# A change to a kernel

A Trainium2 kernel in Tile. Each change is traced through the code before it is run; then its result is given, and at the end why.

## The inputs

From the reference program:

~~~python
D_MODEL = 1024
BATCH = 1
SEQ = 256
DEPTH = 1
EPS = 1e-6
MLA_HEADS = 8
MLA_NOPE = 64
MLA_ROPE = 32
MLA_V = 64
MLA_QK = MLA_NOPE + MLA_ROPE
MLA_Q_LORA = 384
MLA_KV_LORA = 256
ROPE_THETA = 10000.0
Q_BLOCK = 128
GDN_HEADS = 8
GDN_DK = 64
GDN_DV = 64
CONV_WIDTH = 4
CHUNK = 64
MLA_OUT = MLA_HEADS * MLA_V
GDN_OUT = GDN_HEADS * GDN_DV
D_MIX = MLA_OUT + GDN_OUT
IN_SIZES = (MLA_Q_LORA, MLA_KV_LORA, MLA_ROPE,
            GDN_HEADS * GDN_DK, GDN_HEADS * GDN_DK, GDN_HEADS * GDN_DV,
            GDN_HEADS * GDN_DV, GDN_HEADS, GDN_HEADS)
IN_DIM = sum(IN_SIZES)
CONV_CH = 2 * GDN_HEADS * GDN_DK + GDN_HEADS * GDN_DV
N_EXPERTS = 32
TOP_K = 4
D_EXPERT = D_MODEL
SWIGLU_ALPHA = 1.702
SWIGLU_LIMIT = 7.0
EXPERT_BLOCK = 256
kernel_name = 'hybrid_mla_gdn_moe_adaln_block'
~~~

The reference program's inputs, by name, type and shape:

~~~text
x: float32 [1, 256, 1024]
c: float32 [1, 1024]
positions: int32 [1, 256]
ada_w: float32 [1, 1024, 6144]
ada_b: float32 [1, 6144]
norm1_g: float32 [1, 1024]
w_in: float32 [1, 1024, 2736]
q_norm_g: float32 [1, 384]
w_q_b: float32 [1, 384, 768]
kv_norm_g: float32 [1, 256]
w_kv_b: float32 [1, 256, 1024]
mla_out_g: float32 [1, 512]
conv_w: float32 [1, 4, 1536]
A_log: float32 [1, 8]
dt_bias: float32 [1, 8]
gdn_norm_g: float32 [1, 64]
w_out: float32 [1, 1024, 1024]
norm2_g: float32 [1, 1024]
router_w: float32 [1, 1024, 32]
router_b: float32 [1, 32]
w_gate_up: float32 [1, 32, 1024, 2048]
b_gate_up: float32 [1, 32, 2048]
w_down: float32 [1, 32, 1024, 1024]
b_down: float32 [1, 32, 1024]
final_g: float32 [1024]
~~~

## The kernel

This version passes the check below. Parts that the changes do not touch are left out, as marked.

~~~python
import numpy as np
from contextlib import ExitStack
import concourse.bass as bass
import concourse.tile as tile
from concourse import mybir
from concourse._compat import with_exitstack
F32 = mybir.dt.float32
F32R = mybir.dt.float32r
I32 = mybir.dt.int32
BF16 = mybir.dt.bfloat16
AF = mybir.ActivationFunctionType
OP = mybir.AluOpType
AX = mybir.AxisListType
PSUM = bass.MemoryType.PSUM
D = 1024
T = 256
EPS = 1e-6
NE = 32
CAP = 64
BIG = 3.0e38
_COLS = {}
_n = 0
# ... lines 23 to 29 left out
NCONST = _n
# ... lines 31 to 33 left out
    def put(name, a):
        lo, hi = _COLS[name]
        c[:, lo:hi] = a.reshape(128, hi - lo)
# ... lines 37 to 105 left out
class Arena:
    def __init__(self):
        self.holes = []
    def add(self, t, cols):
        self.holes.append((t, 0, cols))
    def alloc(self, n, low=False):
        fit = [h for h in self.holes if h[2] - h[1] >= n]
        if not fit:
            raise MemoryError(f"{n} of {sorted(h[1:] for h in self.holes)}")
        t, lo, hi = min(fit, key=lambda h: h[2] - h[1] if not low else h[1])
        at = lo if low else hi - n
        self.holes.remove((t, lo, hi))
        for h in ((t, lo, at), (t, at + n, hi)):
            if h[2] > h[1]:
                self.holes.append(h)
        return Buf(t, at, n)
    def free(self, *bufs):
        for b in bufs:
            t, lo, hi = b.t, b.at, b.at + b.n
            for h in list(self.holes):
                if h[0] is t and h[2] == lo:
                    lo = h[1]
                    self.holes.remove(h)
                elif h[0] is t and h[1] == hi:
                    hi = h[2]
                    self.holes.remove(h)
            self.holes.append((t, lo, hi))
    def room(self, n):
        return sum((h[2] - h[1]) // n for h in self.holes)
class Buf:
    def __init__(self, t, at, n):
        self.t, self.at, self.n = t, at, n
        self.ap = t[:, at:at + n]
    def __getitem__(self, k):
        return self.ap[k]
    def r(self, *a, **k):
        return self.ap.rearrange(*a, **k)
class Rot:
    def __init__(self, mem, n, bufs):
        self.b = [mem.alloc(n) for _ in range(bufs)]
        self.mem, self.i = mem, 0
    def __call__(self):
        self.i += 1
        return self.b[self.i % len(self.b)].ap
    def free(self):
        self.mem.free(*self.b)
ARENA = 34816
NSLOT = 6
NSMALL = 4062
STATIC = 2
GWAYS = [(0, "P"), (1, "A"), (2, "P"), (3, "A")]
ITEMS = [(r, 0) for r in (0, 1, 6, 7, 8, 9)]
_rest = [r for r in range(10, NE)]
for _r in (2, 3, 4, 5):
    ITEMS += [(_r, 0), (_r, 1)] + [(r, 0) for r in _rest[:5]]
    _rest = _rest[5:]
ITEMS += [(r, 0) for r in _rest]
def plan_chunks():
    use = []
    def add(kind, n):
        use.extend(c for c in ((kind, ITEMS[n][0], k) for k in range(8 if kind == "gu" else 4)) if c not in use)
    for n in range(len(ITEMS) + 1):
        if n < len(ITEMS):
            add("gu", n)
        if n:
            add("dn", n - 1)
    return use
@with_exitstack
def tile_hybrid_layer(ctx: ExitStack, tc: tile.TileContext, A, out: bass.AP, dbg=None, stop=None):
    nc = tc.nc
    dbg = dbg or {}
    def dump(name, t):
        if name in dbg:
            nc.gpsimd.dma_start(dbg[name], t)
    cst = ctx.enter_context(tc.tile_pool(name="cst", bufs=1))
    slots = ctx.enter_context(tc.tile_pool(name="slots", bufs=1))
    ps = ctx.enter_context(tc.tile_pool(name="ps", bufs=1, space=PSUM)).tile([128, 4096], F32, name="ps")
    mem = Arena()
    mem.add(cst.tile([128, ARENA], F32, name="arena"), ARENA)
    al, fr = mem.alloc, mem.free
    def bank(i, n=1):
        return ps[:, 512 * i:512 * (i + n)]
    class Banks:
        def __init__(self, *ids):
            self.ids, self.i = ids, 0
        def __call__(self, name=None):
            self.i += 1
            return bank(self.ids[(self.i - 1) % len(self.ids)])
    smalls = cst.tile([128, NSMALL], F32, name="smalls")
    used = [0]
    def sm(name, n):
        at = used[0]
        used[0] += n
        assert used[0] <= NSMALL
        return smalls[:, at:at + n]
    def c3(name, *shape):
        ap = sm(name, int(np.prod(shape)))
        if len(shape) == 1:
            return ap
        if len(shape) == 2:
            return ap.rearrange("p (a b) -> p a b", a=shape[0])
        return ap.rearrange("p (a b c) -> p a b c", a=shape[0], b=shape[1])
    def bcast_row(ap, n):
        return bass.AP(tensor=ap.tensor, offset=ap.offset, ap=[[0, 128], [1, n]])
    def bc(ap, *shape):
        return ap.to_broadcast([ap.shape[0]] + list(shape))
    V, S, PE, G = nc.vector, nc.scalar, nc.tensor, nc.gpsimd
# ... lines 213 to 215 left out
    def XA(*a, **k):
        if not table:
            return S.activation(*a, **k)
        with tc.issue_after(table[-1].ins):
            return S.activation(*a, **k)
    def rstd(dst, src, scale):
        XA(dst, src, AF.Ln, bias=eps_t, scale=scale)
        XA(dst, dst, AF.Exp, scale=-0.5)
    last_hi = [None]
    def f32(ap):
        return ap.bitcast(F32)
    def mm3(o, a, b, start, stop):
        PE.matmul(o, a[0], b[0], start=start, stop=False, skip_group_check=True)
        PE.matmul(o, a[0], b[1], start=False, stop=False, skip_group_check=True)
        PE.matmul(o, a[1], b[0], start=False, stop=stop, skip_group_check=True)
    def split(hi, lo, src, eng=None):
        last_hi[0] = S.activation(hi, src, AF.Copy)
        (eng or V).tensor_tensor(lo, src, f32(hi), op=OP.subtract)
    cT = sm("cT", 8)
    nc.sync.dma_start(cT, A["c"])
    posi = cst.tile([128, T], I32, name="posi")
    nc.scalar.dma_start(posi, bcast_row(A["positions"], T))
    K = cst.tile([128, NCONST], F32, name="K")
    nc.scalar.dma_start(K[:, 0:129], A["consts"][:, 0:129])
    early = sm("early", 1137)
# ... lines 241 to 249 left out
    GR = [(0, 1), (1, 1), (2, 2), (4, 2), (6, 2)]
# ... lines 251 to 270 left out
    def kc(name):
        lo, hi = _COLS[name]
        return K[:, lo:hi]
# ... lines 274 to 276 left out
    ones = sm("ones", 128)
# ... lines 278 to 285 left out
    def sigm(dst, src):
        XA(dst, src, AF.Exp, scale=-1.0)
        XA(dst, dst, AF.Ln, bias=1.0)
        XA(dst, dst, AF.Exp, scale=-1.0)
# ... lines 290 to 292 left out
    ss1, r1, cs = sm("ss1", 2), sm("r1", 2), sm("cs", 8)
# ... lines 294 to 302 left out
    def rotary():
        V.tensor_copy(kk, posi)
        V.tensor_scalar(ang, kk, kc("freq"), None, op0=OP.mult)
        MAGIC = 12582912.0
        V.tensor_scalar(kk, ang, 0.15915494309189535, MAGIC, op0=OP.mult, op1=OP.add)
        V.tensor_scalar(kk, kk, MAGIC, None, op0=OP.subtract)
# ... lines 309 to 337 left out
    FS = [slots.tile([128, 2048], F32R, name=f"fs{i}", tag=f"slot{i}") for i in range(NSLOT)]
    hH = FS[0].rearrange("p (k t) -> p k t", k=8)
    hL = FS[1].rearrange("p (k t) -> p k t", k=8)
    turn = [0]
    def wslot():
        turn[0] += 1
        return FS[2 + turn[0] % (NSLOT - 2)]
# ... lines 345 to 409 left out
    def load_vz(s, b):
        for w, a in zip(b, range(2)):
            nc.sync.dma_start(w.rearrange("p (k n) -> p k n", k=4),
                              A["w_in"][a * 512:(a + 1) * 512, 1712 + s * 512:2224 + s * 512].rearrange("(k p) n -> p k n", p=128))
        return b
# ... lines 415 to 423 left out
    def conv(ac, src, m):
        S.activation(ac, src, AF.Identity, scale=cwc[:, 3, m:m + 1])
        for s in (1, 2, 3):
            V.scalar_tensor_tensor(ac[:, s:256], src[:, 0:256 - s], cwc[:, 3 - s, m:m + 1], ac[:, s:256], op0=OP.mult, op1=OP.add)
    QNb = al(2048)
    QN = QNb.r("p (m s t) -> p m s t", m=4, s=2)
# ... lines 430 to 463 left out
    V.tensor_scalar(rq, rq, 0.125, None, op0=OP.mult)
# ... lines 465 to 471 left out
    V.tensor_tensor(e2, e2, e1, op=OP.min)
# ... lines 473 to 475 left out
    XA(beta, bv, AF.Exp, scale=-1.0)
    V.tensor_scalar(beta, beta, 1.0, None, op0=OP.add)
    V.reciprocal(beta, beta)
    XA(e2, e2, AF.Ln, bias=1.0)
    V.scalar_tensor_tensor(e2, e1, 0.0, e2, op0=OP.max, op1=OP.add)
# ... lines 481 to 487 left out
    V.tensor_tensor(bhf, bhf, kk2, op=OP.mult)
# ... lines 489 to 506 left out
    def pair():
        b = al(1024)
        return b, [b[:, 0:512], b[:, 512:1024]]
    def h8(ap):
        return ap.rearrange("p (h i) -> p h i", h=8)
    def over(ap):
        return ap[:, None, :].to_broadcast([128, 8, 64])
    def along(ap, n=8):
        return ap[:, :, None].to_broadcast([ap.shape[0], n, 64])
# ... lines 516 to 520 left out
        PE.matmul(p, lt, dM[t], start=True, stop=True)
        XA(decI[t], p, AF.Exp)
        V.tensor_tensor(h8(decI[t]), h8(decI[t]), over(le64), op=OP.mult)
# ... lines 524 to 538 left out
            def m4(ap):
                return ap[:, cl].rearrange("p (m i) -> p m i", m=4)
# ... lines 541 to 547 left out
    VC = VCb.r("p (m t) -> p m t", m=4)
    pv = [bank(4), bank(5)]
    for m in range(4):
        for k in range(8):
            PE.matmul(pv[m // 2][:, (m % 2) * 256:(m % 2) * 256 + 256],
                      vw[k // 4][:, (k % 4) * 512 + m * 128:(k % 4) * 512 + m * 128 + 128], hT[:, k], start=k == 0, stop=k == 7)
    fr(*vwb)
    zw = load_vz(1, [slots.tile([128, 2048], F32, name=f"zs{i}", tag=f"slot{i}") for i in (2, 3)])
    sl = c3("sl", 2, 2)
    tm2 = Rot(mem, 512, 2)
    for t in range(2):
        sq = tm2()
        S.activation(sq[:, 0:384], lat[:, t, 0:384], AF.Square, accum_out=sl[:, t, 0:1])
        sq = tm2()
        S.activation(sq[:, 0:256], lat[:, t, 384:640], AF.Square, accum_out=sl[:, t, 1:2])
    rstd(sl[:, :, 0], sl[:, :, 0], 1.0 / 384)
    rstd(sl[:, :, 1], sl[:, :, 1], 1.0 / 256)
    for t in range(2):
        S.activation(lat[:, t, 0:384], lat[:, t, 0:384], AF.Identity, scale=sl[:, t, 0:1])
        S.activation(lat[:, t, 384:640], lat[:, t, 384:640], AF.Identity, scale=sl[:, t, 1:2])
    lTb = al(1280)
    lT = lTb.r("p (k t) -> p k t", k=5)
    for k in range(5):
        p = M2()
        for t in range(2):
            PE.transpose(p[:, t * 128:(t + 1) * 128], lat[:, t, k * 128:(k + 1) * 128], ident)
        col = qgc[:, k:k + 1] if k < 3 else kgc[:, k - 3:k - 2]
        S.activation(lT[:, k], p[:, 0:256], AF.Identity, scale=col)
    gslot = [slots.tile([128, 2048], F32, name=f"gs{i}", tag=f"slot{i}") for i in range(NSLOT - 2, NSLOT)]
    cols = c3("cols", 3, 8)
    gt1c, sh2c, G2c = cols[:, 0], cols[:, 1], cols[:, 2]
    accs = [al(1024), al(1024)]
    def gemv(pair):
        for k in range(8):
            for s, (v, way) in enumerate(pair):
                b, acc = gslot[s][:, k % 2 * 1024:k % 2 * 1024 + 1024], accs[s].ap
                nc.sync.dma_start(b, A["ada_w"][k * 128:(k + 1) * 128, (2 + v) * 1024:(3 + v) * 1024])
                if way == "P":
                    for j in range(4):
                        PE.matmul(bank(3)[32 * j:32 * j + 32, 0:256], bc(cs[:, k:k + 1], 32), b[:, 256 * j:256 * j + 256],
                                  start=k == 0, stop=k == 7, tile_position=(0, 32 * j))
                elif way == "A":
                    S.activation(b if k else acc, b, AF.Copy, scale=cs[:, k:k + 1])
                    if k:
                        G.tensor_tensor(acc, acc, b, op=OP.add)
                elif k:
                    V.scalar_tensor_tensor(acc, b, cs[:, k:k + 1], acc, op0=OP.mult, op1=OP.add)
                else:
                    V.tensor_scalar(acc, b, cs[:, k:k + 1], None, op0=OP.mult)
        for s, (v, way) in enumerate(pair):
            p, acc = bank(3), accs[s]
            if way == "P":
                S.activation(acc[:, 0:256], p[:, 0:256], AF.Copy)
            if v == 3:
                return s
            if way == "P":
                for i in range(2):
                    PE.transpose(p[:, 256 + i * 128:384 + i * 128], acc[:, i * 128:(i + 1) * 128], ident)
                o = p[:, 256:512:32].rearrange("p (i j) -> p j i", i=2)
            else:
                for m in range(8):
                    PE.matmul(p[:, m:m + 1], acc[:, m * 128:(m + 1) * 128], ones[:, 0:1], start=True, stop=True)
                o = p[:, 0:8].rearrange("p (j i) -> p j i", j=4)
            V.tensor_tensor(cols[:, v].rearrange("p (j i) -> p j i", j=4), o,
                            abc[:, 16 + 8 * v:24 + 8 * v].rearrange("p (j i) -> p j i", j=4), op=OP.add)
    gemv(GWAYS[0:2])
    g16 = "p (g i) -> p g i"
    MDb, TTb, TNb = al(512), al(512), al(512)
    PPb = MDb
    T64b, T64 = pair()
    V.memset(T64b.ap, 0.0)
    MT16, T16 = MTb.r(g16, g=16), T64b.r(g16, g=16)
    for r in range(4):
        rs, cl = slice(32 * r, 32 * r + 32), slice(32 * (r % 2), 32 * (r % 2) + 32)
        for t in range(2):
            hs = slice(8 * t, 8 * t + 8)
            if r % 2:
                S.activation(MDb.r(g16, g=16)[rs, hs], MT16[rs, hs, cl], AF.Copy)
            else:
                V.tensor_copy(MDb.r(g16, g=16)[rs, hs], MT16[rs, hs, cl])
    XXb, off = al(1024), al(512)
    X0b, X1b = Buf(XXb.t, XXb.at, 512), Buf(XXb.t, XXb.at + 512, 512)
    gi = "p (g h i) -> p i h g"
    V.tensor_tensor(X0b.r(g16, g=16), MDb.r(g16, g=16), kc("neg16")[:, None, :].to_broadcast([128, 16, 32]), op=OP.mult)
    G.tensor_tensor(off.r(g16, g=16), MDb.r(g16, g=16), kc("lev16")[:, None, :].to_broadcast([128, 16, 32]), op=OP.mult)
# ... lines 633 to 647 left out
    def diag(o, a, b, t):
        for h in range(8):
            for r in range(4):
                rs, cl = slice(32 * r, 32 * r + 32), slice(256 * t + 32 * h, 256 * t + 32 * h + 32)
                PE.matmul(o[rs, 32 * h:32 * h + 32], a[rs, cl], b[rs, cl], start=True, stop=True, tile_position=(32 * r, 32 * r))
# ... lines 653 to 699 left out
    with tc.issue_after(inv16.ins):
        for t in range(2):
# ... lines 702 to 711 left out
            for q in range(2):
                V.tensor_tensor(Kt[t].rearrange("p (q m d) -> p q m d", q=2, m=4)[:, q],
                                p.rearrange("p (m q d) -> p q m d", m=4, q=2)[:, q],
                                along(etail[:, t, q * 4:q * 4 + 4], 4), op=OP.mult)
    fr(VCb)
    pz2 = [bank(6), bank(7)]
    cH, cL = hH, hL
    zb = al(1024)
    z = zb.r("p (t n) -> p t n", t=2)
    for t in range(2):
        for k in range(8):
            PE.matmul(pz2[t], hT[:, k, t * 128:t * 128 + 128], zw[k // 4][:, (k % 4) * 512:(k % 4) * 512 + 512], start=k == 0, stop=k == 7)
    with tc.issue_after(inv16.ins):
        for t in range(2):
            sg = tv()
            sigm(sg, pz2[t])
            V.tensor_mul(z[:, t], pz2[t], sg)
            G.tensor_tensor(z[:, t].rearrange("p (h d) -> p h d", h=8), z[:, t].rearrange("p (h d) -> p h d", h=8),
                            gg[:, None, :].to_broadcast([128, 8, 64]), op=OP.mult)
    gacc = accs[gemv(GWAYS[2:4])]
    V.scalar_tensor_tensor(G2c, G2c, 1.0, n2c, op0=OP.add, op1=OP.mult)
    rw2 = c3("rw2", 8, NE)
    V.tensor_tensor(rw2, rw, G2c[:, :, None].to_broadcast([128, 8, NE]), op=OP.mult)
    p = bank(3)
    for k in range(8):
        PE.matmul(p[:, 0:NE], bc(sh2c[:, k:k + 1], 128), rw[:, k], start=k == 0, stop=k == 7)
    V.tensor_tensor(rb, rb, p[:, 0:NE], op=OP.add)
    TE = MT
    for t in range(2):
        V.tensor_tensor(h8(TE[t]), h8(T64[t]), along(neg_eg[:, t]), op=OP.mult)
# ... lines 742 to 745 left out
    for n in range(4):
        t, c = divmod(n, 2)
        r = slice(c * 64, c * 64 + 64)
        if n:
            pks = [bank(0), bank(1)]
            for s in range(2):
                for m in range(4):
# ... lines 753 to 756 left out
            V.tensor_copy(kS[r, 0:256], pks[0][r, 0:256])
            S.activation(kS[r, 256:512], pks[1][r, 0:256], AF.Copy)
            for q in range(2):
                V.tensor_tensor(og[t][r, q * 256:(q + 1) * 256].rearrange("p (m i) -> p m i", m=4),
                                pks[q][r, 256:512].rearrange("p (m i) -> p m i", m=4),
                                along(eg[r, t, q * 4:q * 4 + 4], 4), op=OP.mult)
        pu = bank(2)
        for i in range(8):
            cl = slice(i * 64, i * 64 + 64)
            PE.matmul(pu[r, cl], T64[t][r, cl], Vt[t][r, cl], start=True, stop=not n)
            if n:
                PE.matmul(pu[r, cl], TE[t][r, cl], kS[r, cl], start=False, stop=True)
        V.tensor_tensor(h8(vn[t][r]), h8(pu[r]), along(bhf[r, t]), op=OP.mult)
        if n < 3:
            pkv = bank(0)
            for m in range(4):
                for q in range(2):
# ... lines 774 to 798 left out
        def rope(p):
            tm = tm2()
            raw, tm = tm[:, 0:256], tm[:, 256:512]
            S.activation(raw, p[:, 0:256], AF.Copy)
            PE.matmul(p[:, 256:512], kc("rot"), raw, start=True, stop=True)
            V.tensor_mul(raw, raw, cosT)
            V.tensor_mul(tm, p[:, 256:512], sinT)
            return raw, tm
# ... lines 807 to 812 left out
        for i, eng in enumerate((V, G)):
# ... lines 814 to 835 left out
    wob = {}
    fr(hTb)
    wob[2] = al(2048)
    fr(latb, lTb, rtb, csb, wqb_b, wkv_b)
    for k in (3, 0, 1):
        wob[k] = al(2048)
# ... lines 842 to 862 left out
    SC = 96.0 ** -0.5
# ... lines 864 to 867 left out
    sr = Rot(mem, 512, 3)
    ptr = Rot(mem, 512, 2)
    for t in range(2):
        L = 128 * (t + 1)
        for m in range(4):
# ... lines 873 to 881 left out
            for q in range(2):
                XA(s[:, q], pss[:, q], AF.Exp, bias=mx[:, q:q + 1], scale=SC, accum_out=su[:, q:q + 1])
            V.reciprocal(su, su)
            for q in range(2):
                V.tensor_scalar(s[:, q], s[:, q], su[:, q:q + 1], None, op0=OP.mult)
            p = bank(6)
            for q in range(2):
                for b in range(t + 1):
                    PE.transpose(p[:, q * L + b * 128:q * L + b * 128 + 128], s[:, q, b * 128:(b + 1) * 128], ident)
            pt = ptr()[:, 0:2 * L]
            S.activation(pt, p[:, 0:2 * L], AF.Copy)
            po = bank(7)[:, m * 128:(m + 1) * 128]
            for q in range(2):
                h = 2 * m + q
# ... lines 896 to 898 left out
            V.tensor_copy(oT[:, m, t * 128:(t + 1) * 128], po)
    pms = bank(4)[:, 0:256]
    for m in range(4):
        sq = tm2()
        S.activation(sq[:, 0:256], oT[:, m], AF.Square)
        PE.matmul(pms, ones, sq[:, 0:256], start=m == 0, stop=m == 3)
    rm = tm2()[:, 0:256]
    rstd(rm, pms, 1.0 / 512)
    for m in range(4):
        V.scalar_tensor_tensor(oT[:, m], oT[:, m], ogc[:, m:m + 1], rm, op0=OP.mult, op1=OP.mult)
        split(cH[:, m], cL[:, m], oT[:, m])
    pmx = [bank(0), bank(1), bank(2), bank(3)]
    def mix(dc):
        return pmx[dc // 2][:, (dc % 2) * 256:(dc % 2) * 256 + 256]
    wsp = {}
    for i in range(2, NSLOT):
        FS[i] = slots.tile([128, 2048], F32R, name=f"fw{i}", tag=f"slot{i}")
    for k in (4, 5, 6, 7, 0, 1, 2, 3):
        w = wslot()
        split(w[:, 0:1024], w[:, 1024:2048], wob[k // 2][:, (k % 2) * 1024:(k % 2) * 1024 + 1024], G)
        wsp[k] = (w[:, 0:1024], w[:, 1024:2048])
        if k > 3:
            for dc in range(8):
                c = slice(dc * 128, dc * 128 + 128)
                mm3(mix(dc), (wsp[k][0][:, c], wsp[k][1][:, c]), (cH[:, k], cL[:, k]), k == 4 and dc % 2 == 0, False)
    fr(*wob.values())
    x2T = xT
    pl, pq2 = bank(4), bank(5)
    for dc in range(8):
        c = slice(dc * 128, dc * 128 + 128)
        for k in range(4):
            mm3(mix(dc), (wsp[k][0][:, c], wsp[k][1][:, c]), (cH[:, k], cL[:, k]), False, k == 3)
        V.scalar_tensor_tensor(x2T[:, dc], mix(dc), gt1c[:, dc:dc + 1], x2T[:, dc], op0=OP.mult, op1=OP.add)
        sq = t2()[:, 0:256]
        S.activation(sq, x2T[:, dc], AF.Square)
        j = dc % 4
        js = slice(32 * j, 32 * j + 32)
        PE.matmul(pl[js, 0:256], rw2[:, dc], x2T[:, dc], start=dc < 4, stop=dc > 3, tile_position=(0, 32 * j))
        PE.matmul(pq2[js, 0:256], ones[:, 0:32], sq, start=dc < 4, stop=dc > 3, tile_position=(0, 32 * j))
    plS, pqS = t2()[:, 0:256], t2()[:, 0:256]
    S.activation(plS, pl[:, 0:256], AF.Copy)
    V.tensor_copy(pqS, pq2[:, 0:256])
    p = bank(6)
    for t in range(2):
        PE.matmul(p[:, 64 + t:65 + t], pqS[:, t * 128:(t + 1) * 128], kc("rep4")[:, 0:1], start=True, stop=True)
        routed = PE.matmul(p[:, t * NE:(t + 1) * NE], plS[:, t * 128:(t + 1) * 128], kc("rep4"), start=True, stop=True)
    r2 = sm("r2", 2)
    rstd(r2, p[:, 64:66], 1.0 / D)
    lg, l2, M, W = c3("lg", 2, NE), c3("l2", 2, NE), c3("M", 2, NE), c3("W", 2, NE)
    for t in range(2):
        V.scalar_tensor_tensor(lg[:, t], p[:, t * NE:(t + 1) * NE], r2[:, t:t + 1], rb, op0=OP.mult, op1=OP.add)
    bd, gt2, g2b = early[:, 0:1024], K[:, 129:641], al(1024)
    nc.sync.dma_start(bd[NE:2 * NE], A["b_down"])
    nc.sync.dma_start(g2b.ap, bcast_row(A["gt2_b"], D))
    p = bank(7)
    for b in range(2):
        PE.matmul(p, ones, gacc[:, b * 512:(b + 1) * 512], start=True, stop=True)
        V.tensor_tensor(g2b[:, b * 512:(b + 1) * 512], g2b[:, b * 512:(b + 1) * 512], p, op=OP.add)
        G.tensor_copy(gt2[b * 64:b * 64 + 64], g2b[b * 64:b * 64 + 64, b * 512:(b + 1) * 512])
    G.tensor_tensor(bd[NE:2 * NE], bd[NE:2 * NE], g2b[NE:2 * NE], op=OP.mult)
    fr(g2b, *accs)
    sr.free()
    ptr.free()
    t2.free()
    tv.free()
    tm2.free()
    fr(XXb, zb, qhb, khb, vtb, oTb)
    for i in range(NSLOT):
        mem.add(slots.tile([128, 2048], F32, name=f"ws{i}", tag=f"slot{i}"), 2048)
    trib, onesb = K[:, 963:1027].bitcast(BF16), early[:, 1024:1088].bitcast(BF16)
    Mb = early[:, 1088:1120].bitcast(BF16).rearrange("p (t e) -> p t e", t=2)
    G.tensor_copy(trib, tri)
    G.tensor_copy(onesb, ones)
    v8, nm, den = c3("v8", 2, 8), sm("nm", 2), sm("den", 2)
    for t in range(2):
        V.max(v8[:, t], lg[:, t])
    V.tensor_scalar(nm, v8[:, :, 0], -1.0, None, op0=OP.mult)
    V.memset(v8[:, :, 4:8], BIG)
    for t in range(2):
        V.match_replace(l2[:, t], v8[:, t], lg[:, t], -BIG)
    def spin(n, after):
        for _ in range(n):
            with tc.issue_after(after.ins):
                after = PE.matmul(bank(2), ident, bgu, start=True, stop=True)
    spin(2, routed)
    V.tensor_tensor(Mb, l2, lg, op=OP.not_equal)
    pb = Banks(4, 5, 6, 7)
    pp, pq = pb("ppos"), bank(3)
    PE.matmul(pp[:, 0:NE], trib, Mb[:, 0], start=True, stop=True)
    PE.matmul(pp[:, NE:2 * NE], trib, Mb[:, 1], start=True, stop=False)
    spin(1, PE.matmul(pp[:, NE:2 * NE], onesb, Mb[:, 0], start=False, stop=True))
    V.tensor_tensor(M, l2, lg, op=OP.not_equal)
    for t in range(2):
        S.activation(W[:, t], lg[:, t], AF.Exp, bias=nm[:, t:t + 1])
        V.scalar_tensor_tensor(W[:, t], W[:, t], 1.0, M[:, t], op0=OP.mult, op1=OP.mult, accum_out=den[:, t:t + 1])
        V.reciprocal(den[:, t:t + 1], den[:, t:t + 1])
        V.tensor_scalar(W[:, t], W[:, t], den[:, t:t + 1], None, op0=OP.mult)
    for t in range(2):
        PE.matmul(pq[:, 0:NE], onesb, Mb[:, t], start=t == 0, stop=t == 1)
    for t in range(2):
        PE.matmul(pq[0:NE, NE:NE + 1], Mb[:, t], onesb[:, 0:1], start=t == 0, stop=t == 1)
    pw = c3("posw", 2, 2, NE)
    V.scalar_tensor_tensor(pw[:, :, 0], pp[:, 0:2 * NE].rearrange("p (t e) -> p t e", t=2), 1.0, M, op0=OP.add, op1=OP.mult)
    V.tensor_copy(pw[:, :, 1], W)
    px = Banks(0, 1)
    xb = al(2048)
    xt = xb.r("p (t d) -> p t d", t=2)
    for t in range(2):
        for q in range(2):
            p = px()
            for d in range(4):
                PE.transpose(p[:, d * 128:(d + 1) * 128], x2T[:, 4 * q + d, t * 128:(t + 1) * 128], ident)
            S.activation(xt[:, t, q * 512:(q + 1) * 512], p, AF.Copy)
    fr(xTb)
    dump("x2", xt)
    chunks, chunk, last = plan_chunks(), {}, {}
    for n, (r, _) in enumerate(ITEMS):
        last[r] = n
    regs = {}
    def expert(r):
        if r < STATIC:
            return slice(r, r + 1)
        if r not in regs:
            regs[r] = nc.sync.value_load(idx[0:1, r:r + 1], min_val=0, max_val=NE - 1)
        return bass.ds(regs[r], 1)
    def pump(static=False):
        while chunks and mem.room(2048) > 0 and not (static and chunks[0][1] >= STATIC):
            kind, r, k = chunks.pop(0)
            b = al(2048, low=True)
            if kind == "gu":
                nc.sync.dma_start(b.ap, A["w_gate_up"][expert(r), k * 128:(k + 1) * 128, :].rearrange("a p n -> (a p) n"))
            else:
                nc.sync.dma_start(b.r("p (a n) -> p a n", a=2),
                                  A["w_down"][expert(r), k * 256:(k + 1) * 256, :].rearrange("e (a p) n -> p (e a) n", p=128))
            chunk[kind, r, k] = b
    xgb = [al(1024) for _ in range(2)]
    ohb = K[:, 707:963]
    pwb = [al(256) for _ in range(2)]
    pwTr = Rot(mem, 256, 2)
    mt2 = Rot(mem, 512, 4)
    yr = Rot(mem, 512, 2)
    pump(static=True)
    dump("M", M)
    dump("W", W)
    if stop == 'prologue':
        for t in range(2):
            nc.sync.dma_start(out[t * 128:(t + 1) * 128, :], xt[:, t])
        return
    PW, XT, PWT, ACT, YE = {}, {}, {}, {}, {}
    oh = ohb.rearrange("p (t n) -> p t n", t=2)
    def hot(eng, o, r, half, sc):
        for t in range(2):
            at = (posB if half else pos)[:, t, r:r + 1] if r >= STATIC else pw[:, t, 0, r:r + 1]
            eng.tensor_scalar(o[:, t], iota if r >= STATIC else kc("iota1"), at, sc[:, t], op0=OP.is_equal, op1=OP.mult)
    r2t = r2.rearrange("p (t a) -> p t a", t=2)
    def places(b):
        PW[b] = pwb[b % 2].r("p (t n) -> p t n", t=2)
        XT[b] = xgb[b % 2].r("p (k n) -> p k n", k=8)
        for eng, dst in ((V, oh), (G, PW[b])):
            for i, (r, half) in enumerate(ITEMS[2 * b:2 * b + 2]):
                hot(eng, dst[:, :, i * CAP:(i + 1) * CAP], r, half, r2t if eng is V else (wr if r >= STATIC else W)[:, :, r:r + 1])
    def fetch(b, k, o, c):
        for t in range(2):
            PE.matmul(o, xt[:, t, k * 128:(k + 1) * 128], oh[:, t, c], start=t == 0, stop=t == 1)
        S.activation(XT[b][:, k, c], o, AF.Identity, bias=sh2c[:, k:k + 1], scale=G2c[:, k:k + 1])
    def gather(b):
        places(b)
        for q in range(2):
            p = pb("pgx")
            for k in range(4 * q, 4 * q + 4):
                fetch(b, k, p[:, k % 4 * 128:k % 4 * 128 + 128], slice(0, 128))
    def swiglu(pgu):
        gt = mt2()
        V.tensor_scalar(gt, pgu[0], 7.0, None, op0=OP.min)
        sg = mt2()
        S.activation(sg, gt, AF.Sigmoid, scale=1.702)
        up = mt2()
        V.tensor_scalar(up, pgu[1], 7.0, -7.0, op0=OP.min, op1=OP.max)
        V.scalar_tensor_tensor(up, up, 1.0, gt, op0=OP.add, op1=OP.mult)
        V.tensor_mul(up, up, sg)
        return up
    def gate_up(n, before=lambda k: None):
        b, i, e = n // 2, n % 2, ITEMS[n][0]
        xg = XT[b]
        pgu = [pb("pgate"), pb("pup")]
        def four(x, w, start, stop):
            for j in range(4):
                PE.matmul(pgu[j // 2][j % 2 * 64:j % 2 * 64 + 64, :], x(j), w(j), start=start, stop=stop, tile_position=(0, j % 2 * 64))
        for k in range(8):
            before(k)
            w = chunk["gu", e, k]
            four(lambda j: xg[:, k, i * CAP:(i + 1) * CAP], lambda j: w[:, j * 512:(j + 1) * 512], k == 0, k == 7)
            if k == 3:
                four(lambda j: bc(sel[:, j, e:e + 1] if e >= STATIC else ident[:, 32 * j + e:32 * j + e + 1], 64), lambda j: bgu, False, False)
            if n == last[e]:
                fr(w)
                pump()
        ACT[n] = swiglu(pgu)
    def transp(n):
        b, i = n // 2, n % 2
        p = pb("pat")
        for k in range(4):
            PE.transpose(p[:, k * 128:(k + 1) * 128], ACT[n][:, k * 128:(k + 1) * 128], ident)
        at = mt2()
        S.activation(at, p, AF.Copy)
        ACT[n] = at
        if n % 2:
            p = pb("ppw")
            for t in range(2):
                PE.transpose(p[:, t * 128:(t + 1) * 128], PW[b][:, t], ident)
            PWT[n // 2] = pwTr()
            S.activation(PWT[n // 2], p[:, 0:256], AF.Copy)
    def down(n):
        e = ITEMS[n][0]
        at = ACT[n].rearrange("p (q h s) -> p q h s", q=4, h=2)
        p = pb("pdn")
        for f in range(8):
            h, q = divmod(f, 4)
            w = chunk["dn", e, f // 2].r("p (a n) -> p a n", a=2)[:, f % 2]
            for b in range(2):
                PE.matmul(p[b * 64:(b + 1) * 64, :], at[:, q, h], w[:, b * 512:(b + 1) * 512],
                          start=f == 0, stop=f == 7, tile_position=(0, b * 64))
            if f % 2 and n == last[e]:
                fr(chunk["dn", e, f // 2])
                pump()
        if n % 2 == 0:
            YE[n // 2] = [yr(), yr()]
        for b in range(2):
            r = slice(b * 64, b * 64 + 64)
            V.tensor_mul(YE[n // 2][b][n % 2 * 64:n % 2 * 64 + 64], p[r], gt2[r])
    def scatter(m):
        for t in range(2):
            for b in range(2):
                PE.matmul(py[t][b], PWT[m][:, t * 128:(t + 1) * 128], YE[m][b], start=False, stop=False, skip_group_check=True)
    def blocks():
        mr = c3("mr", 2, NE)
        V.tensor_scalar(mr, pos, 0.0, None, op0=OP.is_ge)
        po = pb("poff")
        for t in range(2):
            PE.matmul(po[0:NE, 0:1], mr[:, t], ones[:, 0:1], start=t == 0, stop=t == 1)
        nbt, nb = sm("nbt", 3), sm("nb", 1)
        V.tensor_tensor(nbt[0:NE], po[0:NE, 0:1].to_broadcast([NE, 3]), kc("thr")[0:NE], op=OP.is_gt)
# ... lines 1141 to 1147 left out
        V.tensor_scalar(kb, pos, 64.0, None, op0=OP.is_ge)
# ... lines 1149 to 1151 left out
        V.tensor_scalar(slot1, slot1, 1.0, None, op0=OP.add)
        V.tensor_tensor(ob, kb, kc("passes")[:, None, :].to_broadcast([128, 2, NE]), op=OP.subtract)
        V.tensor_scalar(mr, ob, 0.0, None, op0=OP.is_ge)
        V.tensor_tensor(ob, ob, bfrom[:, None, :].to_broadcast([128, 2, NE]), op=OP.add)
        V.tensor_scalar(ob, ob, 1.0, None, op0=OP.add)
        V.tensor_tensor(ob, ob, mr, op=OP.mult)
        V.tensor_scalar(ob, ob, 1.0, None, op0=OP.subtract)
        brank, boh, bexp = sm("brank", 1), sm("boh", NE), sm("bexp", 1)
        V.tensor_scalar(boh[0:16], bto[0:16], kc("ecol")[0:16], 0.0, op0=OP.is_le, op1=OP.add, accum_out=brank[0:16])
        V.tensor_scalar(boh[0:16], iota[0:16, 0:NE], brank[0:16], None, op0=OP.is_equal)
        PE.matmul(po[0:16, 192:192 + NE], bc(kc("ecol")[0:NE], 16), perm[0:NE], start=True, stop=True)
# ... lines 1163 to 1165 left out
        bidx = cst.tile([1, 17], I32, name="bidx")
# ... lines 1167 to 1171 left out
    NI = len(ITEMS)
    def ranks():
        V.scalar_tensor_tensor(krow, pq[:, 0:NE], 64.0, kc("krow"), op0=OP.mult, op1=OP.add)
        V.scalar_tensor_tensor(kcol[0:NE], pq[0:NE, NE:NE + 1], 64.0, kc("kcol")[0:NE], op0=OP.mult, op1=OP.add)
        V.tensor_scalar(junk[0:NE], krow[0:NE], kcol[0:NE], 0.0, op0=OP.is_gt, op1=OP.add, accum_out=rank[0:NE])
        V.tensor_scalar(perm[0:NE], iota[0:NE, 0:NE], rank[0:NE], None, op0=OP.is_equal)
        pi = pb("pidx")
        PE.matmul(pi[0:1, 0:NE], kc("ecol")[0:NE], perm[0:NE], start=True, stop=True)
        V.tensor_copy(idx, pi[0:1, 0:NE])
    krow, kcol = sm("krow", NE), sm("kcol", 1)
    junk, rank, perm = sm("junk", NE), sm("rank", 1), sm("perm", NE)
    idx = cst.tile([1, NE], I32, name="idx")
    places(0)
    pg = [pb("pgx"), pb("pgx")]
    def fetch1(i, k):
        at = 256 * i + k // 2 * 64
        fetch(0, k, pg[k % 2][:, at:at + 64], slice(i * CAP, (i + 1) * CAP))
    def before(k):
        fetch1(0, k)
        if k:
            fetch1(1, k - 1)
        if k == 1:
            ranks()
    gate_up(0, before)
    fetch1(1, 7)
    pT = pb("ppwT")
    for t in range(2):
        PE.transpose(pT[0:2 * NE, t * 128:(t + 1) * 128], pw[:, t].rearrange("p a e -> p (a e)"), ident)
    pwT = sm("pwT", 256)
    V.tensor_copy(pwT[0:2 * NE], pT[0:2 * NE, 0:256])
    perm2 = sm("perm2", 2 * NE)
    pr = pb("prank")
    PE.matmul(pr[:, 128:128 + NE], kc("rep")[0:NE], perm[0:NE], start=True, stop=True)
# ... lines 1205 to 1217 left out
    V.tensor_tensor(sel, permr[:, None, :].to_broadcast([128, 4, NE]), kc("quart")[:, :, None].to_broadcast([128, 4, NE]), op=OP.mult)
    py = [[bank(2 * t + b) for b in range(2)] for t in range(2)]
    def bias():
        for t in range(2):
            for b in range(2):
                PE.matmul(py[t][b], pwT[NE:2 * NE, t * 128:(t + 1) * 128], bd[NE:2 * NE, b * 512:(b + 1) * 512], start=True, stop=False, skip_group_check=True)
    transp(0)
    for n in range(1, NI + 1):
        if n < NI:
            if n % 2 == 0:
                gather(n // 2)
            gate_up(n)
        if n == 1:
            bias()
        if n == 3:
            bfrom, bto, ob, slot1, bidx, ctr = blocks()
# ... lines 1234 to 1236 left out
        if n % 2 == 0:
            scatter(n // 2 - 1)
    fg = al(1024)
    nc.sync.dma_start(fg.ap, bcast_row(A["final_g"], D))
    def overflow():
        wsl = [al(2048) for _ in range(12)]
# ... lines 1243 to 1246 left out
        pw = pwb[0][:, 0:256].rearrange("p (t a s) -> p t a s", t=2, a=2)
        xg = xgb[0][:, 0:512].rearrange("p (k s) -> p k s", k=8)
        nblocks = nc.values_load(bidx[0:1, 16:17], min_val=0, max_val=16)
        with tc.For_i(0, nblocks, 1) as it:
# ... lines 1251 to 1258 left out
            for t in range(2):
                V.scalar_tensor_tensor(br, bm[:, t], 1.0, slot1[:, t], op0=OP.mult, op1=OP.mult, accum_out=bs[:, t:t + 1])
                V.scalar_tensor_tensor(br, bm[:, t], 1.0, wr[:, t], op0=OP.mult, op1=OP.mult, accum_out=bw[:, t:t + 1])
                V.tensor_scalar(oh[:, t], iota, 1.0, bs[:, t:t + 1], op0=OP.add, op1=OP.is_equal)
                V.tensor_scalar(pw[:, t], oh[:, t, None, :].to_broadcast([128, 2, CAP]), bw[:, t:t + 1], None, op0=OP.mult)
                V.tensor_scalar(oh[:, t], oh[:, t], r2[:, t:t + 1], None, op0=OP.mult)
            V.tensor_scalar(br, bto, ctr, None, op0=OP.is_gt)
            V.scalar_tensor_tensor(br, bfrom, ctr, br, op0=OP.is_le, op1=OP.mult)
            V.scalar_tensor_tensor(br, br, 1.0, permr, op0=OP.mult, op1=OP.mult, accum_out=bsel)
            V.tensor_scalar(bsel4, kc("quart"), bsel, None, op0=OP.mult)
            V.tensor_scalar(ctr, ctr, 1.0, None, op0=OP.add)
# ... lines 1270 to 1273 left out
            for k in range(8):
                S.activation(xg[:, k], p[:, k * 64:(k + 1) * 64], AF.Identity, bias=sh2c[:, k:k + 1], scale=G2c[:, k:k + 1])
            pgu = [pb("pgate"), pb("pup")]
            for a in range(2):
                for h in range(2):
                    j = 2 * a + h
                    o = pgu[a][h * 64:(h + 1) * 64, :]
                    PE.matmul(o, bc(bsel4[:, j:j + 1], 64), bgu, start=True, stop=False, tile_position=(0, h * 64))
                    for k in range(8):
                        PE.matmul(o, xg[:, k], wsl[k][:, j * 512:(j + 1) * 512], start=False, stop=k == 7,
                                  tile_position=(0, h * 64))
            up = swiglu(pgu)
# ... lines 1286 to 1288 left out
            at = mt2()
            S.activation(at, p, AF.Copy)
            at = at.rearrange("p (q h s) -> p q h s", q=4, h=2)
            p = pb("ppw")
            for t in range(2):
                PE.transpose(p[:, t * 128:(t + 1) * 128], pw[:, t].rearrange("p a s -> p (a s)"), ident)
            pt = pwTr()
            S.activation(pt, p[:, 0:256], AF.Copy)
            p = pb("pdn")
            for f in range(8):
                h, q = divmod(f, 4)
                w = wsl[8 + f // 2].r("p (a n) -> p a n", a=2)[:, f % 2]
                for b in range(2):
                    PE.matmul(p[b * 64:(b + 1) * 64, :], at[:, q, h], w[:, b * 512:(b + 1) * 512],
                              start=f == 0, stop=f == 7, tile_position=(0, b * 64))
            ye = yr()
            V.tensor_mul(ye, p, gt2)
            for t in range(2):
                for b in range(2):
                    r = slice(b * 64, b * 64 + 64)
                    PE.matmul(py[t][b], pt[r, t * 128:(t + 1) * 128], ye[r, :], start=False, stop=False, skip_group_check=True)
        fr(*wsl)
    overflow()
    ss3 = sm("ss3", 2)
    with tc.manual_schedule(engines={mybir.EngineType.Activation}):
        S.activation(ss3, ctr.to_broadcast([128, 2]), AF.Square)
        S.preload_act_table_set("natural_log_exp_and_others")
        for t in range(2):
            ot = al(1024)
            xa = xt[:, t]
            V.tensor_add(xa, xa, ps[:, 1024 * t:1024 * t + 1024])
            S.activation(ot.ap, xa, AF.Square, accum_out=ss3[:, t:t + 1])
            rstd(ss3[:, t:t + 1], ss3[:, t:t + 1], 1.0 / D)
            for b in range(2):
                bs = slice(b * 512, (b + 1) * 512)
                V.scalar_tensor_tensor(ot[:, bs], xa[:, bs], ss3[:, t:t + 1], fg[:, bs], op0=OP.mult, op1=OP.mult)
                nc.sync.dma_start(out[t * 128:(t + 1) * 128, bs], ot[:, bs])
def kernel(**inputs):
    import concourse.bacc as _bacc
    from concourse.bass_utils import run_bass_kernel_spmd as _run
    nc = _bacc.Bacc("TRN2", target_bir_lowering=False, num_devices=1)
    arrays, aps = {}, {}
    for name, a in layout(**inputs).items():
        arrays[f"in_{name}_dram"] = a
        aps[name] = nc.dram_tensor(f"in_{name}_dram", a.shape, mybir.dt.from_np(a.dtype), kind="ExternalInput").ap()
    o = nc.dram_tensor("out_0_dram", (T, D), F32, kind="ExternalOutput").ap()
# ... lines 1335 to 1339 left out
~~~

## The check

Each version is built for the chip and then run in the instruction-level simulator with its race detector on. The run must end, and the outputs must be finite and agree with the reference within bounds. A version can fail by a data race, a semaphore race, a deadlock, NaN or inf, wrong values, a read of memory that it has not written, or a refusal by the build. The simulator fills memory that was never written with NaN and refuses most reads of bytes that still belong to an earlier tile. Tile gives a tile its slot at its first write; tiles of one tag take their slots in the order in which the code first writes them, while other ready work may be reordered; a deadlock over slots is found when the kernel is built.

## Change 1, to the kernel above

~~~diff
--- before.py
+++ after.py
@@ -154,6 +154,7 @@
 NSMALL = 4062
 STATIC = 2
 GWAYS = [(0, "P"), (1, "A"), (2, "P"), (3, "A")]
+LAND = list(range(20))
 ITEMS = [(r, 0) for r in (0, 1, 6, 7, 8, 9)]
 _rest = [r for r in range(10, NE)]
 for _r in (2, 3, 4, 5):
@@ -591,9 +592,9 @@
                     if k:
                         G.tensor_tensor(acc, acc, b, op=OP.add)
                 elif k:
-                    V.scalar_tensor_tensor(acc, b, cs[:, k:k + 1], acc, op0=OP.mult, op1=OP.add)
+                    (V if way == "V" else G).scalar_tensor_tensor(acc, b, cs[:, k:k + 1], acc, op0=OP.mult, op1=OP.add)
                 else:
-                    V.tensor_scalar(acc, b, cs[:, k:k + 1], None, op0=OP.mult)
+                    (V if way == "V" else G).tensor_scalar(acc, b, cs[:, k:k + 1], None, op0=OP.mult)
         for s, (v, way) in enumerate(pair):
             p, acc = bank(3), accs[s]
             if way == "P":
@@ -728,7 +729,11 @@
             V.tensor_mul(z[:, t], pz2[t], sg)
             G.tensor_tensor(z[:, t].rearrange("p (h d) -> p h d", h=8), z[:, t].rearrange("p (h d) -> p h d", h=8),
                             gg[:, None, :].to_broadcast([128, 8, 64]), op=OP.mult)
+    rowb = al(1024)
+    nc.sync.dma_start(rowb[0:1], A["gt2_b"])
     gacc = accs[gemv(GWAYS[2:4])]
+    G.tensor_tensor(gacc[0:1], gacc[0:1], rowb[0:1], op=OP.add)
+    fr(rowb)
     V.scalar_tensor_tensor(G2c, G2c, 1.0, n2c, op0=OP.add, op1=OP.mult)
     rw2 = c3("rw2", 8, NE)
     V.tensor_tensor(rw2, rw, G2c[:, :, None].to_broadcast([128, 8, NE]), op=OP.mult)
@@ -911,23 +916,23 @@
     def mix(dc):
         return pmx[dc // 2][:, (dc % 2) * 256:(dc % 2) * 256 + 256]
     wsp = {}
-    for i in range(2, NSLOT):
+    for i in range(2, 5):
         FS[i] = slots.tile([128, 2048], F32R, name=f"fw{i}", tag=f"slot{i}")
-    for k in (4, 5, 6, 7, 0, 1, 2, 3):
-        w = wslot()
-        split(w[:, 0:1024], w[:, 1024:2048], wob[k // 2][:, (k % 2) * 1024:(k % 2) * 1024 + 1024], G)
+    def addend(k, dc, start, stop):
+        c = slice(dc * 128, dc * 128 + 128)
+        mm3(mix(dc), (wsp[k][0][:, c], wsp[k][1][:, c]), (cH[:, k], cL[:, k]), start, stop)
+    for n, k in enumerate((4, 5, 6, 7, 0, 1, 2, 3)):
+        w = FS[2 + n % 3]
+        split(w[:, 0:1024], w[:, 1024:2048], wob[k // 2][:, (k % 2) * 1024:(k % 2) * 1024 + 1024], G if n < 4 else V)
         wsp[k] = (w[:, 0:1024], w[:, 1024:2048])
-        if k > 3:
-            for dc in range(8):
-                c = slice(dc * 128, dc * 128 + 128)
-                mm3(mix(dc), (wsp[k][0][:, c], wsp[k][1][:, c]), (cH[:, k], cL[:, k]), k == 4 and dc % 2 == 0, False)
+        for dc in range(8 if n < 6 else 0):
+            addend(k, dc, n == 0 and dc % 2 == 0, False)
     fr(*wob.values())
     x2T = xT
     pl, pq2 = bank(4), bank(5)
     for dc in range(8):
-        c = slice(dc * 128, dc * 128 + 128)
-        for k in range(4):
-            mm3(mix(dc), (wsp[k][0][:, c], wsp[k][1][:, c]), (cH[:, k], cL[:, k]), False, k == 3)
+        addend(2, dc, False, False)
+        addend(3, dc, False, True)
         V.scalar_tensor_tensor(x2T[:, dc], mix(dc), gt1c[:, dc:dc + 1], x2T[:, dc], op0=OP.mult, op1=OP.add)
         sq = t2()[:, 0:256]
         S.activation(sq, x2T[:, dc], AF.Square)
@@ -947,16 +952,14 @@
     lg, l2, M, W = c3("lg", 2, NE), c3("l2", 2, NE), c3("M", 2, NE), c3("W", 2, NE)
     for t in range(2):
         V.scalar_tensor_tensor(lg[:, t], p[:, t * NE:(t + 1) * NE], r2[:, t:t + 1], rb, op0=OP.mult, op1=OP.add)
-    bd, gt2, g2b = early[:, 0:1024], K[:, 129:641], al(1024)
+    bd, gt2 = early[:, 0:1024], K[:, 129:641]
     nc.sync.dma_start(bd[NE:2 * NE], A["b_down"])
-    nc.sync.dma_start(g2b.ap, bcast_row(A["gt2_b"], D))
-    p = bank(7)
     for b in range(2):
-        PE.matmul(p, ones, gacc[:, b * 512:(b + 1) * 512], start=True, stop=True)
-        V.tensor_tensor(g2b[:, b * 512:(b + 1) * 512], g2b[:, b * 512:(b + 1) * 512], p, op=OP.add)
-        G.tensor_copy(gt2[b * 64:b * 64 + 64], g2b[b * 64:b * 64 + 64, b * 512:(b + 1) * 512])
-    G.tensor_tensor(bd[NE:2 * NE], bd[NE:2 * NE], g2b[NE:2 * NE], op=OP.mult)
-    fr(g2b, *accs)
+        p, c = bank(7), slice(b * 512, (b + 1) * 512)
+        PE.matmul(p, ones, gacc[:, c], start=True, stop=True)
+        S.activation(gt2[b * 64:b * 64 + 64], p[b * 64:b * 64 + 64], AF.Copy)
+        V.tensor_tensor(bd[NE:2 * NE, c], bd[NE:2 * NE, c], p[NE:2 * NE], op=OP.mult)
+    fr(*accs)
     sr.free()
     ptr.free()
     t2.free()
@@ -972,7 +975,6 @@
     v8, nm, den = c3("v8", 2, 8), sm("nm", 2), sm("den", 2)
     for t in range(2):
         V.max(v8[:, t], lg[:, t])
-    V.tensor_scalar(nm, v8[:, :, 0], -1.0, None, op0=OP.mult)
     V.memset(v8[:, :, 4:8], BIG)
     for t in range(2):
         V.match_replace(l2[:, t], v8[:, t], lg[:, t], -BIG)
@@ -988,18 +990,8 @@
     PE.matmul(pp[:, NE:2 * NE], trib, Mb[:, 1], start=True, stop=False)
     spin(1, PE.matmul(pp[:, NE:2 * NE], onesb, Mb[:, 0], start=False, stop=True))
     V.tensor_tensor(M, l2, lg, op=OP.not_equal)
-    for t in range(2):
-        S.activation(W[:, t], lg[:, t], AF.Exp, bias=nm[:, t:t + 1])
-        V.scalar_tensor_tensor(W[:, t], W[:, t], 1.0, M[:, t], op0=OP.mult, op1=OP.mult, accum_out=den[:, t:t + 1])
-        V.reciprocal(den[:, t:t + 1], den[:, t:t + 1])
-        V.tensor_scalar(W[:, t], W[:, t], den[:, t:t + 1], None, op0=OP.mult)
-    for t in range(2):
-        PE.matmul(pq[:, 0:NE], onesb, Mb[:, t], start=t == 0, stop=t == 1)
-    for t in range(2):
-        PE.matmul(pq[0:NE, NE:NE + 1], Mb[:, t], onesb[:, 0:1], start=t == 0, stop=t == 1)
     pw = c3("posw", 2, 2, NE)
     V.scalar_tensor_tensor(pw[:, :, 0], pp[:, 0:2 * NE].rearrange("p (t e) -> p t e", t=2), 1.0, M, op0=OP.add, op1=OP.mult)
-    V.tensor_copy(pw[:, :, 1], W)
     px = Banks(0, 1)
     xb = al(2048)
     xt = xb.r("p (t d) -> p t d", t=2)
@@ -1022,21 +1014,22 @@
             regs[r] = nc.sync.value_load(idx[0:1, r:r + 1], min_val=0, max_val=NE - 1)
         return bass.ds(regs[r], 1)
     def pump(static=False):
-        while chunks and mem.room(2048) > 0 and not (static and chunks[0][1] >= STATIC):
+        free = []
+        while len(free) < len(chunks) and mem.room(2048) > 0 and not (static and chunks[len(free)][1] >= STATIC):
+            free.append(al(2048, low=True))
+        for b in [free[i] for i in LAND] if static else free:
             kind, r, k = chunks.pop(0)
-            b = al(2048, low=True)
             if kind == "gu":
                 nc.sync.dma_start(b.ap, A["w_gate_up"][expert(r), k * 128:(k + 1) * 128, :].rearrange("a p n -> (a p) n"))
             else:
                 nc.sync.dma_start(b.r("p (a n) -> p a n", a=2),
                                   A["w_down"][expert(r), k * 256:(k + 1) * 256, :].rearrange("e (a p) n -> p (e a) n", p=128))
             chunk[kind, r, k] = b
-    xgb = [al(1024) for _ in range(2)]
+    xgb = [al(1024)]
     ohb = K[:, 707:963]
     pwb = [al(256) for _ in range(2)]
     pwTr = Rot(mem, 256, 2)
     mt2 = Rot(mem, 512, 4)
-    yr = Rot(mem, 512, 2)
     pump(static=True)
     dump("M", M)
     dump("W", W)
@@ -1051,10 +1044,12 @@
             at = (posB if half else pos)[:, t, r:r + 1] if r >= STATIC else pw[:, t, 0, r:r + 1]
             eng.tensor_scalar(o[:, t], iota if r >= STATIC else kc("iota1"), at, sc[:, t], op0=OP.is_equal, op1=OP.mult)
     r2t = r2.rearrange("p (t a) -> p t a", t=2)
-    def places(b):
+    def places(b, between=lambda: None):
         PW[b] = pwb[b % 2].r("p (t n) -> p t n", t=2)
         XT[b] = xgb[b % 2].r("p (k n) -> p k n", k=8)
         for eng, dst in ((V, oh), (G, PW[b])):
+            if eng is G:
+                between()
             for i, (r, half) in enumerate(ITEMS[2 * b:2 * b + 2]):
                 hot(eng, dst[:, :, i * CAP:(i + 1) * CAP], r, half, r2t if eng is V else (wr if r >= STATIC else W)[:, :, r:r + 1])
     def fetch(b, k, o, c):
@@ -1077,7 +1072,7 @@
         V.scalar_tensor_tensor(up, up, 1.0, gt, op0=OP.add, op1=OP.mult)
         V.tensor_mul(up, up, sg)
         return up
-    def gate_up(n, before=lambda k: None):
+    def gate_up(n, before=lambda k: None, after=lambda k: None):
         b, i, e = n // 2, n % 2, ITEMS[n][0]
         xg = XT[b]
         pgu = [pb("pgate"), pb("pup")]
@@ -1092,6 +1087,7 @@
                 four(lambda j: bc(sel[:, j, e:e + 1] if e >= STATIC else ident[:, 32 * j + e:32 * j + e + 1], 64), lambda j: bgu, False, False)
             if n == last[e]:
                 fr(w)
+                after(k)
                 pump()
         ACT[n] = swiglu(pgu)
     def transp(n):
@@ -1122,7 +1118,7 @@
                 fr(chunk["dn", e, f // 2])
                 pump()
         if n % 2 == 0:
-            YE[n // 2] = [yr(), yr()]
+            YE[n // 2] = [yr[0](), yr[0]()]
         for b in range(2):
             r = slice(b * 64, b * 64 + 64)
             V.tensor_mul(YE[n // 2][b][n % 2 * 64:n % 2 * 64 + 64], p[r], gt2[r])
@@ -1181,7 +1177,19 @@
     krow, kcol = sm("krow", NE), sm("kcol", 1)
     junk, rank, perm = sm("junk", NE), sm("rank", 1), sm("perm", NE)
     idx = cst.tile([1, NE], I32, name="idx")
-    places(0)
+    def weights():
+        V.tensor_scalar(nm, v8[:, :, 0], -1.0, None, op0=OP.mult)
+        for t in range(2):
+            S.activation(W[:, t], lg[:, t], AF.Exp, bias=nm[:, t:t + 1])
+            V.scalar_tensor_tensor(W[:, t], W[:, t], 1.0, M[:, t], op0=OP.mult, op1=OP.mult, accum_out=den[:, t:t + 1])
+            V.reciprocal(den[:, t:t + 1], den[:, t:t + 1])
+            V.tensor_scalar(W[:, t], W[:, t], den[:, t:t + 1], None, op0=OP.mult)
+        for t in range(2):
+            PE.matmul(pq[:, 0:NE], onesb, Mb[:, t], start=t == 0, stop=t == 1)
+        for t in range(2):
+            PE.matmul(pq[0:NE, NE:NE + 1], Mb[:, t], onesb[:, 0:1], start=t == 0, stop=t == 1)
+        V.tensor_copy(pw[:, :, 1], W)
+    places(0, weights)
     pg = [pb("pgx"), pb("pgx")]
     def fetch1(i, k):
         at = 256 * i + k // 2 * 64
@@ -1190,9 +1198,14 @@
         fetch1(0, k)
         if k:
             fetch1(1, k - 1)
-        if k == 1:
+        if k == 0:
             ranks()
-    gate_up(0, before)
+    def late(k):
+        if k == 7:
+            xgb.append(al(1024))
+            yr.append(Rot(mem, 512, 2))
+    yr = []
+    gate_up(0, before, late)
     fetch1(1, 7)
     pT = pb("ppwT")
     for t in range(2):
@@ -1301,7 +1314,7 @@
                 for b in range(2):
                     PE.matmul(p[b * 64:(b + 1) * 64, :], at[:, q, h], w[:, b * 512:(b + 1) * 512],
                               start=f == 0, stop=f == 7, tile_position=(0, b * 64))
-            ye = yr()
+            ye = yr[0]()
             V.tensor_mul(ye, p, gt2)
             for t in range(2):
                 for b in range(2):
~~~

### Trace

1. The hunks, in order.
 - `LAND = list(range(20))`: a list of landing places for the static weight chunks, in the order of allocation as before.
 - `gemv`: the last two branches may run on G.
 - `rowb = al(1024)`: one row of `gt2_b` is loaded and added to partition 0 of `gacc`, then freed.
 - Mix loop: FS[2..4] only, `FS[2 + n % 3]`, six inline addends, two after; PSUM banks 0-3.
 - `g2b` is removed; bank 7 is read by S into `gt2` and by V into `bd`.
 - `nm`, `W`, `den`, the `pq` matmuls and `pw[:, :, 1]` move into `weights()`.
 - `pump` allocates first, then loads; `xgb` starts with one buffer and `yr` becomes a list filled in `late`.
 - `places` takes `between`, `gate_up` takes `after`, and `ranks()` moves to k == 0.

2. `gemv`. `GWAYS` holds only "P" and "A". Both branches that can now select G need another way, so no GpSimd `scalar_tensor_tensor` is ever issued. That hunk is dead code.

3. `rowb`. For v = 3 the pair index is s = 1, way "A", so `gacc` is `accs[1]`, a per-partition partial sum. `G.tensor_tensor(gacc[0:1], gacc[0:1], rowb[0:1])` has all operands in SBUF at partition 0, which GpSimd may access. Later `PE.matmul(p, ones, gacc[:, c])` sums over 128 partitions, so a bias in one partition enters every output row once, the same value as the removed broadcast add. Bytes read: only `rowb[0:1]`, all 1024 columns written by the DMA. `gemv` allocates nothing, so freeing `rowb` restores the holes. Two points stay unseen: the shape of `A["gt2_b"]` (layout is left out), and whether a 1024-column hole exists there (many allocations are left out).

4. Mix loop by hand. n = 0..7 gives k = 4,5,6,7,0,1,2,3 and slots 2,3,4,2,3,4,2,3. n = 3 rewrites FS[2] after k = 4's matmuls in code; Tile orders that write-after-read. n = 6 puts k = 2 in FS[2], n = 7 puts k = 3 in FS[3]. Inline addends run for n < 6, that is k = 4,5,6,7,0,1; the closing loop adds k = 2 and 3. All eight are added once, and FS[2] and FS[3] are not rewritten before the closing loop reads them.

5. Do the start flags survive with two dc per bank? `n == 0 and dc % 2 == 0` starts the even dc first; the odd dc's first matmul finds cleared bits and overwrites. This is the Trainium skill's idiom for two groups with disjoint columns in one bank (PSUM page). `stop` comes with k = 3. Not retiling slot 5 leaves `gs5` as its last holder; its last use is in the second `gemv`, so `ws5` can follow it.

6. Bank 7. For b = 0, S reads `p[0:64]` and V reads `p[32:64]`, both in quadrant 1. The PSUM page counts two readers of one bank and quadrant as a collision. Both go through the one tile `ps`, and Tile serializes two engines on the same bank, so this closes. V takes a single PSUM input, with `bd` on the same partitions 32-63. `gt2[b * 64:...]` receives 64 rows by 512 columns, as the removed copy gave it.

7. `weights()`. Who reads the moved values before it runs? `pw[:, :, 0]` still comes from `pp` and `M`. `places(0, weights)` first has V write `oh` from `pw[:, t, 0]` and `r2t`, needing no W. Then `between()` writes `nm`, `W`, `den`, `pq` and `pw[:, :, 1]`; only then does G read `W`. `nm` reads column 0 of `v8`, untouched by the memset of columns 4-7. The transposes of `pw` come after `gate_up(0)`. `dump("W", W)` stands earlier but does nothing with an empty `dbg`. Bank 3 is not written between the old and new places, and `bias()` starts `py[1][1]` there after `ranks`.

8. `ranks()` at k = 0. `pb` hands out bank 4 to `pp`, 5 and 6 to `pg`, 7 and 4 to `pgu`, then 5 to `pi`. Does `pi[0:1, 0:NE]` damage a fetch? `fetch1(0, 0)` used bank 5 columns 0:64 and its activation precedes `ranks` in code, so the overlapping write waits for that read. Later fetches into bank 5 start at column 64 or at 256 and above, each a fresh start/stop pair; same-bank TensorE instructions keep queue order. `pq` was written in `weights`. The `pi` matmul waits for V, and V's chain waits only on earlier PE and S work, so there is no cycle.

9. Does `free[i] for i in LAND` have 20 entries? The static prefix is 8 + 8 gate-up chunks for experts 0 and 1, plus 4 down chunks for expert 0: 20. The next chunk is expert 6, which stops the loop. Space in columns: 34816 + 6 × 2048 = 47104. Held: `xb` 2048, `xgb` 1024, `pwb` 512, `pwTr` 512, `mt2` 2048, sum 6144. 47104 − 6144 = 40960 = 20 × 2048, or 163840 bytes per partition, with nothing over.

10. Can fragmentation spoil that zero margin? Best fit gives `xb` an exact 2048 hole. `xgb` halves a second such hole, four 256s fill its rest, and four 512s fill a third. With whole slot tiles as the exact holes, three slots plus 17 pieces of the arena remain: 20. This needs every earlier arena buffer freed; some frees are left out. Under the old totals 19 pieces remained, so the first freed chunk fetched the twentieth static one and the k == 1 `ranks` came before expert 6's index. That fits an otherwise empty arena.

11. Trips of `gate_up(0)`. k = 0: `before(0)` emits `ranks`, which writes `idx`; then `fr(w)` and `pump` take expert 6 and `value_load` reads `idx`, already written in code. Middle trip k = 3: one chunk freed, one loaded. k = 7: `fr(w)`, then `late` takes 1024 + 2 × 512 = 2048, exactly the freed hole; `pump` finds no room. `xgb[1]` exists before `gather(1)`, and `yr[0]` before `down(0)`. Writes into that hole follow the k = 7 matmuls through Tile's tracking. `overflow` also uses `yr[0]()`, so no old call is left.

12. Does the sync queue block itself? The 20 static loads precede the first `value_load`, and `idx` depends on no later load. Expert 6's DMA into a freed chunk waits for PE reads of a chunk already loading. No cycle appears.

13. Weighing. No certain fault was found. The riskiest new access is the `value_load` of `idx` at k = 0, closed by `if k == 0: ranks()` running before `pump()`; next is the exact 20-chunk fit, closed by 47104 − 6144 = 40960. What remains possible is a build refusal: the unseen shape of `gt2_b`, the hole for `rowb`, or an unfreed buffer. The forecast is a pass.

Verdict before the run: it passes the check (chance of passing: 82 in 100).

### Result

The version passed the check.

## Why change 1 passed

A near version read memory that it had not written, or went out of bounds:

~~~text
RuntimeError: Attempt to read data for sbuf tensor idx_2167 (id: 29) accessed memory that's uninitialized
~~~

From that version to this one:

~~~diff
--- before.py
+++ after.py
@@ -1018,5 +1018,4 @@
         while len(free) < len(chunks) and mem.room(2048) > 0 and not (static and chunks[len(free)][1] >= STATIC):
             free.append(al(2048, low=True))
-        print('FREE',len(free),sorted((h[1],h[2]) for h in mem.holes)) if static else 0
         for b in [free[i] for i in LAND] if static else free:
             kind, r, k = chunks.pop(0)
@@ -1200,5 +1199,5 @@
         if k:
             fetch1(1, k - 1)
-        if k == 1:
+        if k == 0:
             ranks()
     def late(k):
~~~

The version could most easily have broken at the first read of `idx`. After `pump(static=True)` the next chunk is a gate-up chunk of expert 6, and expert 6 is not below `STATIC = 2`, so `expert(r)` issues `nc.sync.value_load(idx[0:1, r:r + 1], ...)`. That happens in trip k = 0 of `gate_up(0)`: `before(0)`, the matmuls, `fr(w)`, then `pump()`.

The only printed write of `idx` is `V.tensor_copy(idx, pi[0:1, 0:NE])` in `ranks()`. With `if k == 0: ranks()` it is traced before that load, so Tile can order the load behind it. The near version differs here by `if k == 1:`. There the load of k = 0 precedes any write, and the message names `idx_2167` as uninitialized. The order comes from the code; the refusal of unwritten bytes comes from the stated check.

In the kernel before the change, `k == 1` was enough. `xb`, two `xgb`, `pwb`, `pwTr`, `mt2` and `yr` held 8192 columns. That left 47104 − 8192 = 38912, or 19 chunks, so the pump at k = 0 fetched the twentieth static chunk, which needs no `idx`. Deferring one `xgb` and `yr` freed 2048 columns, so all 20 load early and expert 6 comes one trip sooner.

On a chip. No chip run of this version is shown, and a pass in the simulator leaves that open.

The trace in hindsight. The forecast was right. Step 11 decided it, with the column totals of steps 9 and 10. Step 9 is false in "The next chunk is expert 6, which stops the loop": after 20 allocations the 40960 free columns are used up, so `mem.room(2048) > 0`, tested before the expert, already fails. The result settles the open doubts: the DMA from `A["gt2_b"]` built, `rowb` found its hole, and 20 whole pieces existed, since `free[i] for i in LAND` indexes up to 19. Steps 3 and 10 rested partly on left-out allocations and frees. Step 8 is also incomplete in "start at column 64 or at 256 and above": with `at = 256 * i + k // 2 * 64`, the fetches of k = 4 and k = 6 for i = 0 start at columns 128 and 192. Its conclusion stands, since none of them touches columns 0:32 of `pi`. The other counts hold: eight addends once each, bank 5 for `pi`, and 2048 columns taken by `late`.

To carry over. When a change frees buffer space so that a prefetch loop runs further ahead, recount which trip first fetches by a computed index and check that the index is written before that trip's fetch in code order.
